# A change to a kernel

A Trainium2 kernel in raw Bass. Each change is traced through the code before it is run; then its result is given, and at the end why.

## The inputs

From the reference program:

~~~python
D_MODEL = 1024
BATCH = 1
SEQ = 1024
DEPTH = 2
DEC_BATCH = 8
DEC_SEQ = 4
PAST_LEN = 2048
PAGE_SIZE = 128
N_MIXERS = 2
N_MLA_LAYERS = (DEPTH + 1) // 2
N_RWKV_LAYERS = DEPTH // 2
N_META = 16
D_FF = 4 * D_MODEL
RMS_EPS = 1e-6
NEG_INF = -1e30
MLA_HEADS = 8
QK_NOPE = 128
QK_ROPE = 64
V_HEAD = 128
Q_LORA = 3 * D_MODEL // 8
KV_LORA = D_MODEL // 4
ROPE_THETA = 10000.0
ATTN_SCALE = (QK_NOPE + QK_ROPE) ** -0.5
Q_BLOCK = 128
RWKV_HEAD = 64
RWKV_HEADS = D_MODEL // RWKV_HEAD
DECAY_LORA = 64
AAA_LORA = 64
GATE_LORA = 128
GN_EPS = 64e-5
kernel_name = 'mla_rwkv7_hybrid_step'
~~~

The reference program's inputs, by name, type and shape:

~~~text
x_prompt: float32 [1, 1024, 1024]
x_sample: float32 [8, 4, 1024]
cache_kv_latent: float32 [1, 160, 128, 256]
cache_k_rope: float32 [1, 160, 128, 64]
state_wkv: float32 [1, 8, 16, 64, 64]
state_shift: float32 [1, 8, 1024]
page_table: int32 [8, 16]
meta_tokens: float32 [16, 1024]
norm_mix: float32 [2, 1024]
norm_ffn: float32 [2, 1024]
norm_final: float32 [1024]
mla_w_qkv_a: float32 [1, 1024, 704]
mla_q_a_norm: float32 [1, 384]
mla_kv_a_norm: float32 [1, 256]
mla_w_q_b: float32 [1, 384, 1536]
mla_w_kv_b: float32 [1, 256, 2048]
mla_w_o: float32 [1, 1024, 1024]
rwkv_mu: float32 [1, 6, 1024]
rwkv_w_r: float32 [1, 1024, 1024]
rwkv_w_k: float32 [1, 1024, 1024]
rwkv_w_v: float32 [1, 1024, 1024]
rwkv_w_o: float32 [1, 1024, 1024]
rwkv_decay_w0: float32 [1, 1024]
rwkv_decay_w1: float32 [1, 1024, 64]
rwkv_decay_w2: float32 [1, 64, 1024]
rwkv_a_w0: float32 [1, 1024]
rwkv_a_w1: float32 [1, 1024, 64]
rwkv_a_w2: float32 [1, 64, 1024]
rwkv_g_w1: float32 [1, 1024, 128]
rwkv_g_w2: float32 [1, 128, 1024]
rwkv_k_k: float32 [1, 1024]
rwkv_k_a: float32 [1, 1024]
rwkv_r_k: float32 [1, 16, 64]
rwkv_ln_w: float32 [1, 1024]
rwkv_ln_b: float32 [1, 1024]
ffn_w_up: float32 [2, 1024, 4096]
ffn_w_down: float32 [2, 4096, 1024]
~~~

## The kernel

This version passes the check below. Parts that the changes do not touch are left out, as marked.

~~~python
from contextlib import ExitStack
import concourse.bass as bass
from concourse import mybir
F32 = mybir.dt.float32
F32R = mybir.dt.float32r
I32 = mybir.dt.int32
ALU = mybir.AluOpType
ACT = mybir.ActivationFunctionType
AX = mybir.AxisListType.X
P = 128
D = 1024
KT = D // P
NMETA, SEQ = 16, 1024
NP = NMETA + SEQ
DB, DS = 8, 4
ND = DB * DS
T = NP + ND
PIECES = [(0, 384), (384, 384), (768, T - 768)]
# ... lines 19 to 33 left out
RH, RN = 16, 64
# ... lines 35 to 44 left out
R_MIX, R_FFN, R_FIN, R_MU, R_DW0, R_AW0, R_KK, R_KA, R_RK, R_QN, R_KVN, R_SHIFT = 0, 2, 4, 5, 11, 12, 13, 14, 15, 16, 17, 18
NROW = R_SHIFT + DB
def columns(*parts):
    at, out = 0, {}
# ... lines 49 to 55 left out
class Tally:
    def __init__(self, sem, n=0):
        self.sem, self.n, self.i, self.step, self.start = sem, n, None, 0, 0
    def enter(self, i, step):
        self.i, self.step, self.start = i, step, self.n
    def leave(self, reps, name="", ring=1):
        assert self.step % ring == 0
        assert self.n - self.start == self.step, f"{name} step is {self.n - self.start}"
        self.i, self.n = None, self.start + reps * self.step
    def value(self, back=0):
        v = self.n - back
        return v if self.i is None or not self.step else self.i * self.step + v
    def add(self, ins, by=1):
        ins.then_inc(self.sem, by)
        self.n += by
        return ins
    def expect(self, by=1):
        self.n += by
class Fill:
    def __init__(self, eng, banks, filled, drained):
        self.eng, self.banks, self.filled, self.drained = eng, banks, Tally(filled), drained
    def bank(self, free=False, ahead=0):
        n = self.filled.n + ahead
        if n >= len(self.banks) and not free:
            self.eng.wait_ge(self.drained, self.filled.value(len(self.banks) - 1 - ahead))
        return self.banks[n % len(self.banks)]
    def done(self, ins):
        self.filled.add(ins)
# ... lines 84 to 86 left out
    def __init__(self, sem, per=1):
        self.sem, self.per, self.tally = sem, per, None
    def wait(self, eng, chunk, n=None):
# ... lines 90 to 92 left out
        self.eng, self.banks, self.filled, self.drained = eng, banks, filled, Tally(drained)
    def bank(self):
        self.eng.wait_ge(self.filled, self.drained.value(-1))
        return self.banks[self.drained.n % len(self.banks)]
class Lane:
    def __init__(self, eng, order):
        self.eng, self.order, self.last = eng, Tally(order), None
    def do(self, ins, tally=None):
        self.last = self.order if tally is None else tally
        self.last.add(ins)
    def settle(self):
        self.eng.wait_ge(self.last.sem, self.last.value())
def program(nc, A, O):
    ctx = ExitStack()
    with ctx:
        def sb(name, shape, dt=F32):
            return ctx.enter_context(nc.sbuf_tensor(name, shape, dt))
        def sem(name):
            return ctx.enter_context(nc.semaphore(name))
# ... lines 112 to 115 left out
        hT = sb("hT", [P, KT, T])
        table = sb("table", [P, NTABLE])
        prm = sb("prm", [P, KT, NROW])
# ... lines 119 to 166 left out
        nT = c(KT, T)
# ... lines 168 to 227 left out
        lora = g(T)
        gate = g(T)
        DX = g(KT, T)
# ... lines 231 to 233 left out
        w_mu = g(KT, P)
        stage = [g(NT * 256) for _ in range(2)]
        w_wa = stage[1][:, 0:KT * P].rearrange("p (k n) -> p k n", k=KT)
        w_g = std[:, 0:KT * P].rearrange("p (k n) -> p k n", k=KT)
        shift_out = stage[1][0:9, KT * P:KT * P + D]
# ... lines 239 to 306 left out
        a_filled, a_drained = sem("a_filled"), sem("a_drained")
        v_filled, v_drained = sem("v_filled"), sem("v_drained")
        act_order, dve_order = sem("act_order"), sem("dve_order")
        mark = {}
        in_s, rows_s, zero_s = sem("tables_loaded"), sem("rows_loaded"), sem("zeroed")
        sq_s, norm_s = sem("squares_ready"), sem("normed_ready")
# ... lines 313 to 319 left out
        gather_s = sem("pages_gathered")
        wv_s, wo_s, narrow_s = sem("w_v_loaded"), sem("w_o_loaded"), sem("narrow_waits")
        up_s = [sem(f"w_up_loaded{i}") for i in range(2)]
        dn_s = [sem(f"w_down_loaded{i}") for i in range(2)]
# ... lines 324 to 330 stand in the diff
        whi_s, wlo_s = sem("w_mix_rounded"), sem("w_mix_split")
        wb_used, wl_s, stg_s = sem("w_mix_used"), sem("w_lora_loaded"), [sem(f"staged_stored{i}") for i in range(2)]
        rk_in, v_in, z_out = Beat(sem("r_k_loaded"), 32), [Beat(sem(f"v_loaded{i}"), 16) for i in range(2)], Beat(sem("z_stored"), 16)
        scaled_b, gn_b = Beat(sem("outputs_scaled")), Beat(sem("outputs_normed"))
# ... lines 335 to 355 left out
        h_d = nc.dram_tensor("hidden_scratch", (P, KT * T), F32).ap()
        def meet(eng, here):
            here.add(eng.drain())
            here.n += 4
            eng.wait_ge(meet_s, here.n)
        def arrive(eng, here):
            here.add(eng.drain())
# ... lines 363 to 365 left out
        def _(pe):
            here = Tally(meet_s)
            ra = Fill(pe, BA, a_filled, a_drained)
            rv = Fill(pe, BV, v_filled, v_drained)
# ... lines 370 to 376 left out
            def turn(out, src, rows):
                return pe.transpose(out, src, ident[0:rows, 0:rows])
# ... lines 379 to 393 left out
            def added(layer, out_product, between=None):
                for p in range(3):
# ... lines 396 to 399 left out
                    for k in range(KT):
                        if (p, k) == (2, KT - 1):
                            last = ra.bank()
# ... lines 403 to 409 left out
            def normed():
                norm_t.expect(3)
                pe.wait_ge(norm_s, norm_t.n)
# ... lines 413 to 426 left out
            def norm_piece(scratch, n, p):
                at, w = PIECES[p]
                sq_t.expect()
                pe.wait_ge(sq_s, sq_t.n)
                b = ra.bank()
                for k in range(n):
                    ins = mm(b[:, 0:w], ones, scratch[:, k, at:at + w], k == 0, k == n - 1)
                ra.done(ins)
# ... lines 435 to 454 left out
            for p in range(3):
                norm_t.expect()
                pe.wait_ge(norm_s, norm_t.n)
# ... lines 458 to 474 left out
            pe.wait_ge(norm_s, norm_t.n)
# ... lines 476 to 483 left out
            pe.wait_ge(norm_s, norm_t.n)
            meet(pe, here)
            with pe.Fori(0, H // 2) as i:
# ... lines 487 to 498 left out
                for hh in range(2):
# ... lines 500 to 519 left out
                    if hh == 1:
                        wkv_t.add(pe.drain())
# ... lines 522 to 598 left out
            def values(n, turned_at):
# ... lines 600 to 607 left out
                pe.drain().then_inc(page_used, 1)
# ... lines 609 to 662 left out
            def feed(layer, between):
# ... lines 664 to 669 left out
                def pair(par, between=None):
                    lo_t.expect()
                    pe.wait_ge(hi_s, lo_t.value())
                    for n, (at, w) in enumerate(PIECES):
                        pe.wait_ge(nlo_s, split_at + n + 1)
                        for k in range(2):
                            cols = slice(k * P, (k + 1) * P)
# ... lines 677 to 682 left out
                    for n, (at, w) in enumerate(PIECES):
                        pe.wait_ge(u_s, u_t.value(4 - 2 * n))
                        for k in range(KT):
                            cols = slice(k * P, (k + 1) * P)
# ... lines 687 to 704 left out
            def sums_of(scratch, p, ks, b):
                at, w = PIECES[p]
                sq_t.expect()
# ... lines 708 to 711 left out
            def norm_1(n, k):
                if (n, k) == (1, KT - 1):
                    mark["norm1"] = ra.filled.n
                    ra.done(sums_of(nT, 0, range(KT), ra.bank()))
                if (n, k) == (2, 3):
                    ra.done(sums_of(nT, 1, range(KT), ra.bank()))
            feed(0, norm_1)
            arrive(pe, here)
            last = ra.bank()
            sums_of(nT, 2, range(0, 4), last)
            ra.done(sums_of(nT, 2, range(4, KT), last))
            mark["normed1"] = norm_t.n
            norm_t.expect(3)
            wbu_t, xu_t = Tally(wb_used), Tally(xm_used)
            def through(tally):
                tally.add(pe.drain())
            def lora_sums(b, weights, acts, p, first, last):
                at, w = PIECES[p]
# ... lines 730 to 752 stand in the diff
                pair = [ra.bank(ahead=1), ra.bank(free=True)][::-1]
                ends = []
                for k in range(4):
                    for z in range(2):
                        rows, ct = slice(z * RN, (z + 1) * RN), 4 * half + k
                        ends.append(mm(pair[z][:, k * w:(k + 1) * w], w_lora[rows, ct * P:(ct + 1) * P], lc[rows, 0:w], True, True))
# ... lines 759 to 769 left out
            def key_scales(c, w):
                inv_b.wait(pe, c)
                pair = [rv.bank(ahead=1), rv.bank(free=True)][::-1]
                ends = []
                for k in range(4):
                    for z in range(2):
                        rows, ct = slice(z * RN, (z + 1) * RN), 4 * (k // 2) + 2 * z + k % 2
                        ends.append(mm(pair[z][:, k * w:(k + 1) * w], mix("head_rows")[rows, ct * P:(ct + 1) * P], kn_sum[rows, 0:w], True, True))
                for ins in ends[-2:]:
                    rv.done(ins)
            def big(m, token_major, between=None):
                for blk in range(4):
                    hi, lo = w_hi[blk % 2], w_lo[blk % 2]
                    pe.wait_ge(wlo_s, 4 * m + blk + 1)
                    for p, (at, w) in enumerate(PIECES):
                        if between is not None:
                            between(blk, p)
                        if blk == 0:
                            pe.wait_ge(xlo_s, 3 * m + p + 1)
                        if token_major:
                            for tiles in [(3 * p, 3 * p + 1), (3 * p + 2,)] if p < 2 else [(6, 7), (8,)]:
                                b = ra.bank()
                                for u, t in enumerate(tiles):
                                    rows = slice(t * P, t * P + (P if t < 8 else TAIL))
                                    out = b[0:rows.stop - rows.start, u * 256:(u + 1) * 256]
                                    for k in range(KT):
                                        mm(out, x_hi[:, k, rows], hi[:, k, :], k == 0, False)
                                        mm(out, x_hi[:, k, rows], lo[:, k, :], False, False)
                                        ins = mm(out, x_lo[:, k, rows], hi[:, k, :], False, k == KT - 1)
                                ra.done(ins)
                        else:
                            for m_ in range(2):
                                cols = slice(m_ * P, (m_ + 1) * P)
                                b = ra.bank()
                                for k in range(KT):
                                    mm(b[:, 0:w], hi[:, k, cols], x_hi[:, k, at:at + w], k == 0, False)
                                    mm(b[:, 0:w], hi[:, k, cols], x_lo[:, k, at:at + w], False, False)
                                    ins = mm(b[:, 0:w], lo[:, k, cols], x_hi[:, k, at:at + w], False, k == KT - 1)
                                ra.done(ins)
                        if blk == 3:
# ... lines 810 to 816 stand in the diff
                b = ra.bank()
                lora_sums(b, w_g, nT, p, True, False)
                ra.done(lora_sums(b, w_mu, DX, p, False, True))
            big(1, False)
            def first_chunk(blk, p):
                if (blk, p) == (1, 0):
# ... lines 823 to 825 left out
                if (blk, p) == (2, 0):
                    key_sums(0, P)
                if (blk, p) == (2, 2):
                    key_scales(0, P)
            big(2, True, first_chunk)
            meet(pe, here)
            mark["chunks_a"], mark["chunks_v"] = ra.filled.n, rv.filled.n
            def turn_b_k(c, w):
                bk_b.wait(pe, c)
                for src in (Bt, Kt):
                    for half in range(2):
                        b = ra.bank()
                        for k in range(4):
                            ins = turn(b[0:w, k * P:(k + 1) * P], src[:, 4 * half + k, 0:w], P)
# ... lines 840 to 843 left out
            def turn_bonus(w, summed_at):
                apart(a_drained, ra.filled.value(ra.filled.n - summed_at))
                b = ra.bank(free=ra.filled.n - summed_at <= 3)
                ra.done(turn(b[0:w, 0:P], bonus_rows[:, 0:w], P))
# ... lines 848 to 1061 left out
            def seen_by(ct, n):
                cols = both[ct // 4][:, (ct % 4) * 2 * w:(ct % 4 + 1) * 2 * w]
# ... lines 1064 to 1104 left out
            def change(n):
                b = rv.bank()
                for ct in range(8):
                    for z, rows in enumerate(halves_of):
                        cols = slice((2 * ct + z) * RN, (2 * ct + z + 1) * RN)
# ... lines 1110 to 1152 left out
            def final(n, k):
# ... lines 1154 to 1156 left out
                if group == 0:
                    pe.wait_ge(v_drained, mark["last_adds1"] + KT)
                if group == 1:
                    pe.wait_ge(v_drained, mark["last_adds1"] + 2 * KT)
# ... lines 1161 to 1166 left out
        def _(sp):
            here = Tally(meet_s)
            in_t, rows_t, wa_t, out_t = Tally(in_s), Tally(rows_s), Tally(wa_s), Tally(out_s)
            def load(dst, src, tally):
                tally.add(sp.dma_start(dst, src), 16)
# ... lines 1172 to 1214 left out
            def gather(first, n):
                with sp.Fori(0, n) as j:
# ... lines 1217 to 1220 left out
                    for dst, src in ((at[:, 0:KVL], src_l), (at[:, KVL:], src_r)):
                        sp.dma_start(dst, src).then_inc(gather_s, 16)
            sp.wait_ge(a_drained, mark["latents"] + NQ + 1)
# ... lines 1224 to 1232 left out
            sp.wait_ge(out_s, out_t.n)
# ... lines 1234 to 1250 left out
            w = A["mla_w_o"][0].rearrange("(k p) n -> p k n", p=P)
# ... lines 1252 to 1256 left out
            def feed_weights(layer):
                wu = A["ffn_w_up"][layer].rearrange("(k p) n -> p k n", p=P)
                wd = A["ffn_w_down"][layer].rearrange("(g k p) n -> p g k n", p=P, k=2)
# ... lines 1260 to 1275 left out
                with sp.Fori(0, NG // 2 - 1) as i:
                    for par in range(2):
                        up_t[par].enter(i, 16)
                        dn_t[par].enter(i, 16)
                        sp.wait_ge(lo_s, i * 4 + layer * 2 * NG + 2 * par + 2)
                        group((i + 1) * 2 + par, par)
# ... lines 1282 to 1302 stand in the diff
                load(rc, r_d[bass.ds(c, 1)].rearrange("a p k t -> p (a k) t"), rk_t)
                load(kc, k_d[bass.ds(c, 1)].rearrange("a p k t -> p (a k) t"), rk_t)
            mixe_t, mixw_t = Tally(mixe_s), Tally(mixw_s)
# ... lines 1306 to 1311 stand in the diff
                        sp.wait_ge(stg_s[par], 4 * 64)
                    load_r_k(0)
                    load(w_lora[0:64, :], A["rwkv_decay_w2"][0], mixe_t)
                    load(w_lora[64:P, :], A["rwkv_a_w2"][0], mixe_t)
# ... lines 1316 to 1322 stand in the diff
            load_v(0, 0)
            bonus_b.wait(sp, 0)
            load_r_k(1)
            load_v(1, 1)
            load(w_gate, A["rwkv_g_w2"][0], mixw_t)
            load(lnw, A["rwkv_ln_w"][0].partition_broadcast(P), mixw_t)
            load(lnb, A["rwkv_ln_b"][0].partition_broadcast(P), mixw_t)
# ... lines 1330 to 1336 left out
            for dst, src in [(rc, r_d), (kc, k_d)]:
                load(dst[:, :, 0:TAIL], src[8, :, :, 0:TAIL], rk_t)
            z_b.wait(sp, 6)
            load(vt[0][0:TAIL, :], v_d[8, 0:TAIL, :], v_t[0])
            def load_state(n):
                src = A["state_wkv"][0, n].rearrange("(c z) v k -> z v c k", z=2)
                for z in range(2):
                    load(states[n][z * RN:(z + 1) * RN], src[z], st_t[n // 2])
            def by_sample(dst, first, rows):
                for n in range(DB):
                    at = 32 * (n % 4) + first
                    load(dst[n // 4][at:at + DS, :], rows[NMETA + DS * n:NMETA + DS * (n + 1), :], tok_t)
            tok_t, wo2_t, hid_t = Tally(tok_s), Tally(wo2_s), Tally(hid_s)
            w = A["rwkv_w_o"][0].rearrange("(k p) n -> p k n", p=P)
# ... lines 1351 to 1353 left out
            sp.wait_ge(v_drained, mark["tail_masked"])
# ... lines 1355 to 1362 left out
            sp.wait_ge(a_drained, mark["tail_seen"])
# ... lines 1364 to 1369 left out
            sp.wait_ge(a_drained, mark["tail_solved"])
# ... lines 1371 to 1378 left out
            sp.wait_ge(a_drained, mark["states_out"])
# ... lines 1380 to 1391 left out
            sp.wait_ge(out_s, out_t.n)
        @block.gpsimd
        def _(pool):
# ... lines 1395 to 1419 left out
            def store_block(n):
                par, blk, t = n % 2, n % 4, stg_t[n % 2]
                pool.wait_ge(a_drained, mark["blocks"][n])
                if n >= 8:
                    src = stage[par].rearrange("p (t n) -> p t n", n=256)
                    cols = slice(blk * 256, (blk + 1) * 256)
# ... lines 1426 to 1524 left out
            def store_state(dst, state, n):
                pool.wait_ge(a_drained, mark["state_turns"][n])
# ... lines 1527 to 1538 left out
        def _(act):
            here = Tally(meet_s)
            lane = Lane(act, act_order)
            ring = Drain(act, BA, a_filled, a_drained)
            sq_t, norm_t, max_t = Tally(sq_s), Tally(norm_s), Tally(max_s)
            def take(dst, rows, cols, view=None):
                b = ring.bank()[0:rows, 0:cols]
                lane.do(act.copy(dst, b if view is None else view(b)), ring.drained)
            def norm(src, scratch, n, adds=None):
                for i, (at, w) in enumerate(PIECES):
                    if adds is not None:
                        act.wait_ge(v_drained, adds + KT * (i + 1))
                    lane.do(act.activation(scratch[:, 0:n, at:at + w], src[:, 0:n, at:at + w], ACT.Square), sq_t)
                if norm_t.n:
                    act.wait_ge(norm_s, norm_t.n)
# ... lines 1554 to 1577 left out
            act.wait_ge(v_drained, 3)
# ... lines 1579 to 1581 left out
            act.wait_ge(v_drained, 7)
# ... lines 1583 to 1587 left out
            act.wait_ge(v_drained, 10)
# ... lines 1589 to 1592 left out
            act.wait_ge(v_drained, mark["down"] + 9)
# ... lines 1594 to 1596 left out
            act.wait_ge(norm_s, 3)
# ... lines 1598 to 1600 left out
            act.wait_ge(norm_s, 6)
# ... lines 1602 to 1611 left out
            with act.Fori(0, H // 2) as i:
                ring.drained.enter(i, 2 * (8 + ATT_A))
                exp_t.enter(i, 2 * NQ)
                for hh in range(2):
# ... lines 1616 to 1625 left out
                    def turn(n_):
                        q = Q_ORDER[n_]
                        for j in range(0, q + 1, 4):
                            n = min(4, q + 1 - j)
                            take(pT[n_ % 2][0:QT, j * QT:(j + n) * QT], QT, n * QT)
# ... lines 1631 to 1675 left out
            def feed(layer):
                adds, seen_n = mark[f"adds{layer}"], norm_t.n
                def squares_at(p, ks):
                    at, w = PIECES[p]
                    act.wait_ge(v_drained, adds + KT * p + ks.stop)
                    lane.do(act.activation(n32_at(layer, p)[:, ks, :], hT[:, ks, at:at + w], ACT.Square), sq_t)
                def round_piece(n):
                    at, w = PIECES[n]
                    act.wait_ge(norm_s, seen_n + n + 1)
# ... lines 1685 to 1706 left out
                act.wait_ge(norm_s, seen_n)
# ... lines 1708 to 1737 left out
                u_t.expect(4)
            feed(0)
            arrive(act, here)
            adds_at = mark["last_adds0"]
            def squares_at(p, ks):
                at, w = PIECES[p]
                act.wait_ge(v_drained, adds_at + KT * p + ks.stop)
                lane.do(act.activation(nT[:, ks, at:at + w], hT[:, ks, at:at + w], ACT.Square), sq_t)
            act.wait_ge(norm_s, norm_t.n)
            squares_at(0, slice(0, KT))
            squares_at(1, slice(0, KT))
            deviations_of(KT, 0)
            squares_at(2, slice(0, 4))
            squares_at(2, slice(4, KT))
            deviations_of(KT, 1)
            deviations_of(KT, 2)
            norm_t.expect(3)
            wb_t = [Tally(s) for s in wb_s]
            def round_weights(n):
                par = n % 2
                wb_t[par].expect(16)
                act.wait_ge(wb_s[par], wb_t[par].n)
                act.activation(w_hi[par][:, :, :], w_raw[par][:, :, :], ACT.Copy).then_inc(whi_s, 1)
            def round_mixed(m, p):
                at, w = PIECES[p]
# ... lines 1763 to 1778 stand in the diff
                for half in range(2):
                    for dst, row in ((sw, R_DW0), (rate, R_AW0)):
                        b = ring.bank()
                        for k in range(4):
                            ct = 4 * half + k
                            ins = act.activation(dst[:, ct, 0:w], b[:, k * w:(k + 1) * w], ACT.Sigmoid,
                                                 bias=prm[:, ct, row:row + 1])
                        lane.do(ins, ring.drained)
                        if half == 1:
                            signal(act.drain(), sw_b if dst is sw else rate_b)
            def lora_columns(c, w):
                signal(act.copy(lc[:, 0:w], lora[:, bass.ds(c * P, w)]), lc_b)
# ... lines 1791 to 1796 left out
            def decays(c, w, last=False):
                cum_b.wait(act, c)
                act.activation(pinc[:, :, 0:w], cum[:, :, 0:w], ACT.Exp, scale=-W_SCALE)
                if not last:
# ... lines 1801 to 1805 left out
            def diagonals(c, ma):
                m_b.wait(act, c)
                for i in range(4):
                    rows = slice(32 * i, 32 * i + 32)
                    act.copy(DD[rows, :].rearrange("p (h w) -> p h w", h=RH),
                             ma[rows, :].rearrange("p (h w) -> p h w", h=RH)[:, :, 32 * i:32 * i + 32])
                signal(act.drain(), diag_b)
            def diagonals_tail():
# ... lines 1814 to 1816 left out
                signal(act.drain(), diag_b)
            def spread_tail():
# ... lines 1819 to 1822 left out
                act.drain().then_inc(xt_tail_s, 1)
# ... lines 1824 to 1829 left out
            def bonus_factors(par, w):
                take(coef[par][0:w, 0:RH].rearrange("p (j g z) -> p g j z", j=2, g=4), w, P,
                     lambda b: b.rearrange("p (g n) -> p g n", g=4)[:, :, 0:4].rearrange("p g (j z) -> p g j z", j=2))
                signal(act.drain(), coef_b)
# ... lines 1834 to 1860 left out
            def take_w_64():
                b = ring.bank()
                lane.do(act.copy(XW6[64:P, :], b[64:P, :]), ring.drained)
            def take_x_64():
                b = ring.bank()
                lane.do(act.copy(heads(XT, P)[0:64, :, 64:P], heads(b[:, :], 64)[0:64, :, :]), ring.drained)
# ... lines 1867 to 1884 left out
            def z_to_store(c):
# ... lines 1886 to 1888 left out
                signal(act.drain(), zt_b)
            def chunk(c, par, finish=True, prepare=True, wn=P):
# ... lines 1891 to 1935 left out
                signal(act.drain(), y_b)
# ... lines 1937 to 1954 left out
            for n in range(12):
                m, blk, par = n // 4, n % 4, n % 2
# ... lines 1957 to 1961 left out
                for p, (at, w) in enumerate(PIECES):
# ... lines 1963 to 1970 left out
                        if n >= 1:
                            act.wait_ge(wb_used, n)
                        round_weights(n + 1)
# ... lines 1974 to 1979 stand in the diff
                    for at, w in PIECES:
                        b = ring.bank()
                        lane.do(act.activation(gate[:, at:at + w], b[:, 0:w], ACT.Sigmoid), ring.drained)
# ... lines 1983 to 2004 left out
            for dst in (P1_tail, SA_tail, Y[0]):
                for half in range(2):
                    take(dst[0:TAIL, half * 512:(half + 1) * 512], TAIL, 512)
            signal(act.drain(), y_b)
# ... lines 2009 to 2038 left out
        def _(dve):
            here = Tally(meet_s)
            lane = Lane(dve, dve_order)
            ring = Drain(dve, BV, v_filled, v_drained)
            norm_t = Tally(norm_s)
            def take(dst, rows, cols, view=None):
                b = ring.bank()[0:rows, 0:cols]
                lane.do(dve.tensor_copy(dst, b if view is None else view(b)), ring.drained)
            def norm_piece(src, dst, n, row, seen, at, w):
                seen.expect()
                dve.wait_ge(a_drained, seen.n)
                lane.do(dve.reciprocal(std[:, at:at + w], std[:, at:at + w]))
                lane.settle()
                for k in range(n):
                    ins = dve.scalar_tensor_tensor(out=dst[:, k, at:at + w], in0=src[:, k, at:at + w],
                                                   scalar=prm[:, k, row:row + 1], in1=std[:, at:at + w],
                                                   op0=ALU.mult, op1=ALU.mult)
                lane.do(ins, norm_t)
            def norm(src, dst, n, row, at_mark):
                seen = Tally(a_drained, at_mark)
                for at, w in PIECES:
                    norm_piece(src, dst, n, row, seen, at, w)
            def add_hidden(k, at, w):
                b = ring.bank()
                lane.do(dve.tensor_tensor(hT[:, k, at:at + w], hT[:, k, at:at + w], b[:, 0:w], ALU.add), ring.drained)
# ... lines 2064 to 2073 left out
            for p in range(3):
                norm_piece(hT, nT, KT, R_MIX, Tally(a_drained, mark["norm0"][p]), *PIECES[p])
# ... lines 2076 to 2095 left out
            for p in range(3):
                norm_piece(cq, cq, 3, R_QN, Tally(a_drained, mark["norm_q"][p]), *PIECES[p])
            meet(dve, here)
            max_t, prob_t, exp_t = Tally(max_s), Tally(prob_s), Tally(exp_s)
            with dve.Fori(0, H // 2) as i:
# ... lines 2101 to 2112 left out
                for hh in range(2):
                    for at, w in PIECES:
                        take(kn[hh][:, at:at + w], P, w)
                    def maxima(n_):
                        q, pr, st = Q_ORDER[n_], probs[n_ % 3], stat[0:QT, n_ % 3]
                        for j in range(0, q + 1, 4):
                            n = min(4, q + 1 - j)
                            b = ring.bank()
                            last = j + n == q + 1
# ... lines 2122 to 2197 left out
            def feed(layer):
# ... lines 2199 to 2201 left out
                def scaled(p):
                    at, w = PIECES[p]
                    dve.wait_ge(a_drained, mark[f"feed_norm{layer}"] + p + 1)
# ... lines 2205 to 2236 left out
                u_t.add(dve.drain(), 4)
                seen = Tally(a_drained, mark[f"feed{layer}"])
                def activations():
                    for at, w in PIECES:
                        for k in range(2):
                            r = relu[(seen.n - mark[f"feed{layer}"]) % 4][:, 0:w]
                            seen.expect()
                            dve.wait_ge(a_drained, seen.value())
# ... lines 2245 to 2250 left out
                with dve.Fori(0, NG // 2 - 1) as i:
                    ring.drained.enter(i, 48)
                    seen.enter(i, 12)
                    u_t.enter(i, 12)
                    lane.order.enter(i, 24)
# ... lines 2256 to 2261 left out
                    seen.leave(NG // 2 - 1)
                    u_t.leave(NG // 2 - 1)
                    lane.order.leave(NG // 2 - 1, "dve feed order")
# ... lines 2265 to 2273 left out
            seen = Tally(a_drained, mark["norm1"])
            for k in range(4):
                add_hidden(k, *PIECES[2])
            norm_piece(hT, nT, KT, R_MIX + 1, seen, *PIECES[0])
# ... lines 2278 to 2305 stand in the diff
                if m > 0:
                    dve.wait_ge(xm_used, 3 * m - 3 + p + 1)
                for k in range(KT):
                    ins = dve.scalar_tensor_tensor(out=x_mix[:, k, at:at + w], in0=DX[:, k, at:at + w], scalar=prm[:, k, R_MU + row:R_MU + row + 1],
                                                   in1=nT[:, k, at:at + w], op0=ALU.mult, op1=ALU.add)
                ins.then_inc(xm_s, 1)
            def split_mixed(m, p):
# ... lines 2313 to 2325 stand in the diff
                    dve.tensor_tensor(w_mu[:, :, :], w_g[:, :, :], prm[:, :, R_MU + 5:R_MU + 6].broadcast_to([P, KT, P]), ALU.mult).then_inc(mu_s, 1)
            def signal(ins, beat):
                lane.do(ins, beat.tally)
            def wide(row, w):
                return prm[:, :, row:row + 1].broadcast_to([P, 8, w])
# ... lines 2331 to 2334 left out
            def clamp(c, w):
                b = ring.bank()
                lane.do(dve.tensor_scalar(kn_sum[:, 0:w], b[:, 0:w], 1e-24, None, ALU.max), ring.drained)
                signal(dve.drain(), clamp_b)
            def sums(c, w, last=False):
                t = slice(0, w)
                sw_b.wait(dve, c)
                if last:
# ... lines 2343 to 2346 left out
                else:
# ... lines 2348 to 2351 left out
                    signal(dve.tensor_tensor(cum[:, :, t], cum[:, :, t], mid[:, 0:8].unsqueeze(2).broadcast_to([P, 8, w]),
# ... lines 2353 to 2385 left out
            def masked(dst, heads, table, n):
                for z in range(2):
                    b = ring.bank()
                    lane.do(dve.tensor_tensor(dst.rearrange("p (h z w) -> p h z w", h=heads, z=2)[:, :, z, :],
                                              b[:, 0:heads * n].rearrange("p (h w) -> p h w", h=heads),
                                              table.unsqueeze(1).broadcast_to([P, heads, n]), ALU.mult), ring.drained)
            def before_keys(c, ma):
                for d in range(2):
                    masked(ma[:, d * 1024:(d + 1) * 1024], 4, mix("below"), P)
                signal(dve.drain(), m_b)
            def masked_tail(dst, heads, table, n):
                for z in range(2):
                    b = ring.bank()
                    lane.do(dve.tensor_tensor(dst.rearrange("p (h z w) -> p h z w", h=heads, z=2)[:, :, z, :],
                                              b[0:TAIL, 0:heads * n].rearrange("p (h w) -> p h w", h=heads),
                                              table.unsqueeze(1).broadcast_to([TAIL, heads, n]), ALU.mult), ring.drained)
            def before_keys_tail():
                for d in range(2):
                    masked_tail(M_tail[:, d * 8 * TAIL:(d + 1) * 8 * TAIL], 4, mix("tail_below", TAIL), TAIL)
                signal(dve.drain(), m_b)
# ... lines 2406 to 2410 left out
            def level_16(d):
                b = ring.bank()
                lane.do(dve.tensor_tensor(heads(W4[:, 0:512], 64), heads(b[:, :], 64),
                                          mix("siblings_16").unsqueeze(1).broadcast_to([P, 8, 64]), ALU.mult), ring.drained)
# ... lines 2415 to 2495 left out
            def gated(c, w, out):
# ... lines 2497 to 2501 left out
                signal(dve.drain(), z_b)
# ... lines 2503 to 2507 left out
            def new_half(d):
# ... lines 2509 to 2511 left out
                lane.do(dve.tensor_tensor(new, b[:, :].rearrange("p (k w) -> p k w", k=4),
                                          halves.unsqueeze(1).broadcast_to([P, 4, P]), ALU.mult), ring.drained)
# ... lines 2514 to 2566 left out
            signal(dve.drain(), ka_b)
# ... lines 2568 to 2598 left out
            dve.drain().then_inc(s_done, 1)
# ... lines 2600 to 2608 left out
            def new_state(n):
                b = ring.bank()
                change = b[:, :].rearrange("p (k n) -> p k n", n=RN)
                if n == 0:
                    new, end = state_0, NMETA - 1
                    for z in range(2):
                        rows = slice(z * RN, (z + 1) * RN)
                        ins = dve.tensor_tensor(new[rows], change[rows], S[rows, :, z * RN:(z + 1) * RN], ALU.add)
                else:
                    new, end = states[n - 1], NMETA + DS * n - 1
# ... lines 2619 to 2621 left out
                lane.do(dve.tensor_tensor(new, new, pinc[:, :, end:end + 1].broadcast_to([P, 8, RN]), ALU.mult), sn_t)
            new_state(0)
            variances(8, TAIL)
            new_state(1)
            new_state(2)
            scale_outputs(8, TAIL, Y[0])
# ... lines 2628 to 2634 stand in the diff
                w = P if t < 8 else TAIL
                dve.wait_ge(fin_std, t + 1)
                lane.do(dve.reciprocal(fin[0:w, t, 4:5], fin[0:w, t, 3:4]))
                lane.settle()
                for half, (drained, banks) in enumerate(((a_drained, BA), (v_drained, BV))):
                    cols = slice(half * 512, (half + 1) * 512)
                    dve.scalar_tensor_tensor(out=yout[0:w, t, cols], in0=banks[(mark["tiles"][t][half] - 1) % 4][0:w, 0:512],
                                             scalar=fin[0:w, t, 4:5], in1=w_fin[0:w, cols], op0=ALU.mult, op1=ALU.mult).then_inc(drained, 1)
                dve.drain().then_inc(tile_out, 1)
# ... lines 2644 to 2649 left out
_INS = ["x_prompt", "x_sample", "cache_kv_latent", "cache_k_rope", "state_wkv", "state_shift", "page_table",
        "meta_tokens", "norm_mix", "norm_ffn", "norm_final", "mla_w_qkv_a", "mla_q_a_norm", "mla_kv_a_norm",
        "mla_w_q_b", "mla_w_kv_b", "mla_w_o", "rwkv_mu", "rwkv_w_r", "rwkv_w_k", "rwkv_w_v", "rwkv_w_o",
        "rwkv_decay_w0", "rwkv_decay_w1", "rwkv_decay_w2", "rwkv_a_w0", "rwkv_a_w1", "rwkv_a_w2", "rwkv_g_w1",
        "rwkv_g_w2", "rwkv_k_k", "rwkv_k_a", "rwkv_r_k", "rwkv_ln_w", "rwkv_ln_b", "ffn_w_up", "ffn_w_down"]
_OUTS = [("y_prompt", (1, SEQ, D)), ("y_sample", (DB, DS, D)), ("lat_p", (1, 1, NP, KVL)), ("rope_p", (1, 1, NP, ROPE)),
         ("lat_s", (1, DB, DS, KVL)), ("rope_s", (1, DB, DS, ROPE)), ("wkv_p", (1, 1, RH, RN, RN)),
         ("shift_p", (1, 1, D)), ("wkv_s", (1, DB, RH, RN, RN)), ("shift_s", (1, DB, D))]
def constants():
# ... lines 2659 to 2662 left out
        at, n = TABLE[name] if name in TABLE else MIXTAB[name]
# ... lines 2664 to 2666 left out
    row, col = p[:, None], p[None, :]
# ... lines 2668 to 2695 left out
    half = ROPE // 2
# ... lines 2697 to 2705 left out
    arrays, ins, outs = {}, {}, {}
# ... lines 2707 to 2711 left out
        ins[name] = nc.dram_tensor("in_" + name, a.shape, mybir.dt.from_np(a.dtype), kind="ExternalInput").ap()
# ... lines 2713 to 2717 left out
~~~

## The check

Each version is built for the chip and then run in the instruction-level simulator with its race detector on. The run must end, and the outputs must be finite and agree with the reference within bounds. A version can fail by a data race, a semaphore race, a deadlock, NaN or inf, wrong values, a read of memory that it has not written, or a refusal by the build. The simulator fills memory that was never written with NaN and refuses most reads of bytes that still belong to an earlier tile.

## Change 1, to the kernel above

~~~diff
--- before.py
+++ after.py
@@ -324,7 +324,7 @@
         u_s, hi_s, lo_s = sem("u_ready"), sem("weights_rounded"), sem("weights_split")
         nhi_s, nlo_s = sem("normed_rounded"), sem("normed_split")
         pages = ctx.enter_context(nc.sbuf_tensor("pages", [1, DB * NPG], I32))
-        hid_s = sem("hidden_stored")
+        hid_s, put_s = sem("hidden_loaded"), [sem(f"hidden_stored{p}") for p in range(3)]
         xm_s, xm_used = sem("mixed_ready"), sem("mixed_used")
         wb_s = [sem(f"w_mix_loaded{i}") for i in range(2)]
         dx_s, xhi_s, xlo_s, mu_s, lora_used = sem("differences"), sem("mixed_rounded"), sem("mixed_split"), sem("weights_by_mu"), sem("lora_weights_used")
@@ -730,23 +730,6 @@
                 for k in range(KT):
                     ins = mm(b[:, 0:w], weights[:, k, :], acts[:, k, at:at + w], first and k == 0, last and k == KT - 1)
                 return ins
-            pe.wait_ge(wl_s, 32)
-            three = []
-            for p in range(3):
-                pe.wait_ge(norm_s, mark["normed1"] + p + 1)
-                three.append(ra.bank(ahead=p))
-                lora_sums(three[p], w_wa, nT, p, True, False)
-            pe.wait_ge(mu_s, 1)
-            for p in range(3):
-                pe.wait_ge(dx_s, p + 1)
-                ra.done(lora_sums(three[p], w_mu, DX, p, False, True))
-            pe.drain().then_inc(lora_used, 1)
-            mark["shift"] = ra.filled.n
-            for half in range(2):
-                b = ra.bank()
-                for k in range(4):
-                    ins = turn(b[0:9, k * P:(k + 1) * P], nT[:, 4 * half + k, NP - 1:T:DS], P)
-                ra.done(ins)
             mark["blocks"] = []
             def rates(c, w, half):
                 lc_b.wait(pe, c)
@@ -810,7 +793,27 @@
                             through(xu_t)
                     through(wbu_t)
                     mark["blocks"].append(ra.filled.n)
-            big(0, False)
+            def low_rank(blk, p):
+                if (blk, p) != (1, 0):
+                    return
+                pe.wait_ge(wl_s, 32)
+                three = []
+                for p in range(3):
+                    pe.wait_ge(norm_s, mark["normed1"] + p + 1)
+                    three.append(ra.bank(ahead=p))
+                    lora_sums(three[p], w_wa, nT, p, True, False)
+                pe.wait_ge(mu_s, 1)
+                for p in range(3):
+                    pe.wait_ge(dx_s, p + 1)
+                    ra.done(lora_sums(three[p], w_mu, DX, p, False, True))
+                pe.drain().then_inc(lora_used, 1)
+                mark["shift"] = ra.filled.n
+                for half in range(2):
+                    b = ra.bank()
+                    for k in range(4):
+                        ins = turn(b[0:9, k * P:(k + 1) * P], nT[:, 4 * half + k, NP - 1:T:DS], P)
+                    ra.done(ins)
+            big(0, False, low_rank)
             pe.wait_ge(wl_s, 48)
             pe.wait_ge(mu_s, 2)
             for p in range(3):
@@ -1282,21 +1285,25 @@
                         up_t[par].leave(NG // 2 - 1, "up")
                         dn_t[par].leave(NG // 2 - 1, "down")
             feed_weights(0)
+            def store_hidden(p):
+                at, w = PIECES[p]
+                load(h_d.rearrange("p (k t) -> p k t", k=KT)[:, :, at:at + w], hT[:, :, at:at + w], Tally(put_s[p]))
+            for p in range(2):
+                sp.wait_ge(v_drained, mark["last_adds0"] + KT * (p + 1))
+                store_hidden(p)
             meet(sp, here)
-            load(h_d, hT[:, :, :].rearrange("p k t -> p (k t)"), Tally(hid_s))
             wl_t = Tally(wl_s)
-            for dst, name in [(w_wa[:, :, 0:64], "rwkv_decay_w1"), (w_wa[:, :, 64:P], "rwkv_a_w1")]:
-                load(dst, A[name][0].rearrange("(k p) n -> p k n", p=P), wl_t)
             wb_t = [Tally(s) for s in wb_s]
             def load_block(n):
                 wd = A[("rwkv_w_r", "rwkv_w_k", "rwkv_w_v")[n // 4]][0].rearrange("(k p) n -> p k n", p=P)
                 load(w_raw[n % 2], wd[:, :, n % 4 * 256:(n % 4 + 1) * 256], wb_t[n % 2])
             load_block(0)
+            store_hidden(2)
+            for dst, name in [(w_wa[:, :, 0:64], "rwkv_decay_w1"), (w_wa[:, :, 64:P], "rwkv_a_w1")]:
+                load(dst, A[name][0].rearrange("(k p) n -> p k n", p=P), wl_t)
             load_block(1)
-            sp.wait_ge(a_drained, mark["shift"] + 2)
-            load(O["shift_p"][0], shift_out[0:1, :], out_t)
-            load(O["shift_s"][0], shift_out[1:9, :], out_t)
             sp.wait_ge(norm_s, mark["normed1"] + 3)
+            sp.wait_ge(wl_s, 32)
             load(w_g, A["rwkv_g_w1"][0].rearrange("(k p) n -> p k n", p=P), wl_t)
             rk_t, v_t, st_t = Tally(rk_in.sem), [Tally(v.sem) for v in v_in], [Tally(t) for t in st_in]
             def load_r_k(c):
@@ -1306,6 +1313,10 @@
             for n in range(2, 12):
                 sp.wait_ge(wb_used, n - 1)
                 load_block(n)
+                if n == 2:
+                    sp.wait_ge(a_drained, mark["shift"] + 2)
+                    load(O["shift_p"][0], shift_out[0:1, :], out_t)
+                    load(O["shift_s"][0], shift_out[1:9, :], out_t)
                 if n == 9:
                     sp.wait_ge(xm_s, 9)
                     for par in range(2):
@@ -1316,7 +1327,8 @@
                     load(mix_early, A["mixtable"][:, 0:NEARLY], mixe_t)
                     load(mix_late, A["mixtable"][:, NEARLY:NMIXTAB], mixe_t)
             sp.wait_ge(out_s, out_t.n)
-            sp.wait_ge(hid_s, 16)
+            for p in range(3):
+                sp.wait_ge(put_s[p], 16)
             meet(sp, here)
             def load_v(c, par):
                 load(vt[par], v_d[bass.ds(c, 1)].rearrange("a p d -> p (a d)"), v_t[par])
@@ -1763,16 +1775,16 @@
                 act.wait_ge(xm_s, 3 * m + p + 1)
                 act.activation(x_hi[:, :, at:at + w], x_mix[:, :, at:at + w], ACT.Copy).then_inc(xhi_s, 1)
             round_weights(0)
-            act.wait_ge(hid_s, 16)
-            round_mixed(0, 0)
-            round_mixed(0, 1)
-            for at, w in PIECES:
-                b = ring.bank()
-                act.activation(lora[0:64, at:at + w], b[0:64, 0:w], ACT.Tanh)
-                lane.do(act.copy(lora[64:P, at:at + w], b[64:P, 0:w]), ring.drained)
-            for half in range(2):
-                take(shift_out[:, half * 512:(half + 1) * 512], 9, 512)
-            round_mixed(0, 2)
+            for p in range(3):
+                act.wait_ge(put_s[p], 16)
+                round_mixed(0, p)
+            def low_rank_out():
+                for at, w in PIECES:
+                    b = ring.bank()
+                    act.activation(lora[0:64, at:at + w], b[0:64, 0:w], ACT.Tanh)
+                    lane.do(act.copy(lora[64:P, at:at + w], b[64:P, 0:w]), ring.drained)
+                for half in range(2):
+                    take(shift_out[:, half * 512:(half + 1) * 512], 9, 512)
             def signal(ins, beat):
                 ins.then_inc(beat.sem, 1)
             def both_rates(c, w):
@@ -1974,6 +1986,8 @@
                     first_chunk(n, p)
                     if blk == 3 and m < 2 and p > 0:
                         round_mixed(m + 1, p - 1)
+                if n == 0:
+                    low_rank_out()
                 if blk == 3 and m < 2:
                     round_mixed(m + 1, 2)
                 if n == 3:
@@ -2278,28 +2292,19 @@
             for k in range(4, KT):
                 add_hidden(k, *PIECES[2])
             arrive(dve, here)
-            for at, w in PIECES[1:]:
-                norm_piece(hT, nT, KT, R_MIX + 1, seen, at, w)
-            dve.wait_ge(wl_s, 32)
-            for half, row in ((0, 1), (1, 4)):
-                cols = slice(64 * half, 64 * half + 64)
-                ins = dve.tensor_tensor(w_mu[:, :, cols], w_wa[:, :, cols], prm[:, :, R_MU + row:R_MU + row + 1].broadcast_to([P, KT, 64]), ALU.mult)
-            ins.then_inc(mu_s, 1)
-            lane.settle()
-            for at, w in PIECES:
+            def ahead(p):
+                at, w = PIECES[p]
                 first = max(at, 1)
+                lane.settle()
                 ins = dve.tensor_tensor(DX[:, :, first:at + w], nT[:, :, first - 1:at + w - 1], nT[:, :, first:at + w], ALU.subtract)
-                if at == 0:
+                if p == 0:
                     ins = dve.tensor_scalar(DX[:, :, 0:1], nT[:, :, 0:1], -1.0, None, ALU.mult)
-                if at + w == T:
+                if p == 2:
                     lane.do(ins)
                     lane.settle()
                     ins = dve.tensor_tensor(DX[:, :, NP:T:DS], prm[:, :, R_SHIFT:NROW], nT[:, :, NP:T:DS], ALU.subtract)
                 ins.then_inc(dx_s, 1)
-            dve.drain().then_inc(dve_order, 1)
-            lane.order.expect()
-            lane.last = lane.order
-            lane.settle()
+                dve.wait_ge(dx_s, p + 1)
             def mixed(m, p):
                 at, w = PIECES[p]
                 row = (0, 2, 3)[m]
@@ -2313,13 +2318,30 @@
                 at, w = PIECES[p]
                 dve.wait_ge(xhi_s, 3 * m + p + 1)
                 dve.tensor_tensor(x_lo[:, :, at:at + w], x_mix[:, :, at:at + w], x_hi[:, :, at:at + w].bitcast(F32), ALU.subtract).then_inc(xlo_s, 1)
+            ahead(0)
+            mixed(0, 0)
+            norm_piece(hT, nT, KT, R_MIX + 1, seen, *PIECES[1])
+            split_mixed(0, 0)
+            ahead(1)
+            mixed(0, 1)
+            norm_piece(hT, nT, KT, R_MIX + 1, seen, *PIECES[2])
+            split_mixed(0, 1)
+            ahead(2)
+            mixed(0, 2)
+            split_mixed(0, 2)
+            dve.wait_ge(wl_s, 32)
+            for half, row in ((0, 1), (1, 4)):
+                cols = slice(64 * half, 64 * half + 64)
+                ins = dve.tensor_tensor(w_mu[:, :, cols], w_wa[:, :, cols], prm[:, :, R_MU + row:R_MU + row + 1].broadcast_to([P, KT, 64]), ALU.mult)
+            ins.then_inc(mu_s, 1)
             for m in range(3):
-                mixed(m, 0)
-                mixed(m, 1)
-                split_mixed(m, 0)
-                mixed(m, 2)
-                split_mixed(m, 1)
-                split_mixed(m, 2)
+                if m > 0:
+                    mixed(m, 0)
+                    mixed(m, 1)
+                    split_mixed(m, 0)
+                    mixed(m, 2)
+                    split_mixed(m, 1)
+                    split_mixed(m, 2)
                 if m == 0:
                     dve.wait_ge(lora_used, 1)
                     dve.wait_ge(wl_s, 48)
@@ -2628,7 +2650,7 @@
             for n in range(3, DB + 1):
                 new_state(n)
             gated(8, TAIL, Y[0])
-            dve.wait_ge(hid_s, 16 + 32)
+            dve.wait_ge(hid_s, 32)
             feed(1)
             dve.wait_ge(fin_w, 16)
             def tokens_out(t):
~~~

### Trace

1. The hunks in order.
- Semaphores: `hid_s` is renamed, and `put_s[0..2]` is added.
- PE, first part: the low-rank block leaves its place before `big(0, False)`. It uses `wl_s`, `mu_s`, `dx_s`, `lora_used`, three BA banks plus two for the shift, and `mark["shift"]`.
- PE, second part: the block returns as `low_rank`, run at (blk, p) = (1, 0).
- SP: hT is stored in three pieces, two of them before the meet. The `w_wa` loads follow block 0, the `w_g` load gains `wl_s >= 32`, and the shift stores move to n == 2.
- SP, end of phase: the three `put_s` are awaited.
- ACT: each `round_mixed(0, p)` has its own `put_s[p]`, and `low_rank_out` is called at n == 0.
- DVE: norm, DX, `x_mix` and `x_lo` are interleaved by piece, and `w_mu` comes last. The drain on `dve_order` goes.
- DVE, tail: the wait 16 + 32 on `hid_s` becomes 32.

2. Early stores. Is piece p of hT final when SP reads it? SP waits `v_drained >= mark["last_adds0"] + KT * (p + 1)`, that is +8 and +16. ACT's `squares_at` uses the same threshold with `ks.stop` = 8 for pieces 0 and 1. The DVE adds still running are in columns 768 and up. Piece 2 is stored after `meet(sp, here)`, and DVE arrives by a drain after its adds k = 4..7. The stores and DVE's norm reads do not conflict, both being reads.

3. The `hid_s` values. The old store gave 16 and the reload 32 more. Now only the reload counts on `hid_s`, and DVE waits for 32. Each `put_s[p]` gets one DMA of 16 and waits of 16. SP awaits all three before its next meet, hence before the reload of `h_d`. Any waiter on `hid_s` in left-out lines cannot be seen; the printed ones agree.

4. Reuse of hT. ACT used to wait for the whole store before writing `x_hi`, so `x_hi` (or `x_lo`, written after `xhi_s`) probably lies over hT; the definitions are left out. Can `round_mixed(0, 0)` spoil hT columns that DVE still needs? It writes columns 0..383 after `xm_s >= 1`, following DVE's piece-0 norm. `norm_piece` for piece 1 reads 384..767, disjoint if both have the printed [KT, T] indexing. `round_mixed(0, 1)` needs `xm_s >= 2`, after norm 1, and piece 2 needs 3, after norm 2. `split_mixed(0, p)` waits `xhi_s >= p + 1`, so the same argument holds if `x_lo` is the alias.

5. Lost ordering through the meet. DVE formerly wrote DX and `x_mix` only after `wl_s >= 32`, which lay behind SP's meet. `arrive` does not wait, so `ahead(0)` can now write DX before other engines arrive. Who might still use feed buffers there? DVE has consumed the last adds of piece 2, k = 7, each after its `v_filled`. PE matmuls complete in program order by the Trainium skill's TensorE page, so its feed reads are finished. Weight rounding and splitting precede those matmuls through `hi_s` and `lo_s`. After the feed, PE and ACT touch only nT, hT and std, by piece. This ordering holds without the meet.

6. DVE read-after-write. The Trainium skill warns that the per-op DRAIN does not protect a same-engine read, so each read needs a wait or an explicit drain. `ahead(0)`: `lane.last` is `v_drained` of the last add, which is issued after norm 0 on the strict FIFO; its completion covers nT piece 0. `ahead(1)` and `ahead(2)` settle on `norm_s` after norms 1 and 2. DX's read of nT[first-1] takes one column of the previous piece, already normalised. In piece 2 the strided columns are rewritten after `lane.do(ins)` and `settle`. Then `dve.wait_ge(dx_s, p + 1)` precedes `mixed`, replacing the removed drain. `mixed` to `split_mixed` is closed by `xhi_s`, which ACT raises only after `xm_s`.

7. nT against PE and ACT. While DVE writes nT piece 1, PE may be summing piece 2. DVE's `seen` values are norm1+1, +2, +3; piece p's count comes after its PE sum and ACT deviation. The columns are disjoint, and `ahead(1)` reads none beyond 767.

8. SP weights. `w_wa` is 16 + 16 on `wl_s`. `w_g` lies in std, and its load waits `norm_s >= normed1 + 3` and `wl_s >= 32`. Could the third load's increments meet the wait of 32 early? No: `sp.wait_ge(wl_s, 32)` stands before that load. The wait for 48 then means all three.

9. PE banks. Block 0 fills 3 pieces x 2 = 6 banks. At blk 1, p 0, `ra.bank(ahead=p)` waits drained >= f-3, f-2, f-1, with f the fill count. ACT drains those six in n = 0 without needing more from PE. Then come three fills and two shift fills, `mark["shift"]` = f + 3, and block 1 starts. ACT takes 6, then 5 in `low_rank_out`, then n = 1: the same order. `mark["blocks"][0]` = f now precedes the low-rank fills, consistent with ACT. `low_rank`'s inner loop rebinds only its own p.

10. Deadlock. ACT's `round_weights(0)` needs block 0, loaded before SP's later waits. `round_mixed(0, p)` needs `put_s` and `xm_s`. DVE reaches `mu_s` after `xhi_s >= 3`, without PE's block work. SP reaches `load_block(1)` before waiting for `norm_s`, so `round_weights(1)` can run. PE's `wlo_s >= 2` needs that and a splitter in left-out lines. `low_rank` then needs `wl_s` 32, `mu_s` 1 and `dx_s` 3, all reachable. DVE waits `lora_used`, which does not wait on `mu_s` 2. No cycle appears.

11. stage[1]. `w_wa` takes columns 0..1023 and `shift_out` 1024..2047. Block 0 goes to stage[0] if staging follows par = n % 2. ACT writes stage[1] at n = 1, after `low_rank_out`. PE's reads of `w_wa` precede those fills, and DVE's reads precede `mu_s` 1. Can ACT overwrite `shift_out` before its DMA? That wait would be in lines 1957 to 1961, left out. The relative order on `out_t` is unchanged. SP reaches the stores after `wb_used >= 1` and shift+2, both reached before ACT's n = 1, so a wait at n = 1 on `out_s` cannot cycle. A wait placed earlier could, but no printed line shows one.

12. `w_mu`: the second write needs `lora_used >= 1`, given by PE's drain after the first use, and `wl_s >= 48`. PE waits `mu_s` 2 after `big(0)`. ACT's gate drain stays after n == 3. The order matches.

13. Weighing. No printed line yields a fault. The riskiest new access is ACT writing `x_hi` piece by piece over hT while DVE still normalises; `act.wait_ge(put_s[p], 16)` with `act.wait_ge(xm_s, 3 * m + p + 1)` closes it. The remaining risk is the unseen aliases and the `shift_out` wait. The forecast is a pass.

Verdict before the run: it passes the check (chance of passing: 80 in 100).

### Result

The version passed the check. It also gave the right result on a Trainium2 chip.

## Why change 1 passed

A near version failed with a semaphore race:

~~~text
SemaphoreRace: DVE (I-16309) waits for semaphore $176 w_lora_loaded >= 32, which can be met by SP (I-11753) (incremented it to 16), SP (I-11754) (incremented it to 32) and also by SP (I-11754) (incremented it to 32), SP (I-11757) (incremented it to 48): on hardware the wait may pass after either.
~~~

From that version to this one:

~~~diff
--- before.py
+++ after.py
@@ -1304,4 +1304,5 @@
             load_block(1)
             sp.wait_ge(norm_s, mark["normed1"] + 3)
+            sp.wait_ge(wl_s, 32)
             load(w_g, A["rwkv_g_w1"][0].rearrange("(k p) n -> p k n", p=P), wl_t)
             rk_t, v_t, st_t = Tally(rk_in.sem), [Tally(v.sem) for v in v_in], [Tally(t) for t in st_in]
~~~

The place most easily broken is the count on `wl_s`. Three loads add 16 each: the two into `w_wa`, reaching 32, and `w_g`, reaching 48. DVE and PE both wait for 32 and must see the first two landed.

In the near version `w_g` was issued after only `sp.wait_ge(norm_s, mark["normed1"] + 3)`. DVE produces the last of those norms in `norm_piece(hT, nT, KT, R_MIX + 1, seen, *PIECES[2])`, before its `dve.wait_ge(wl_s, 32)`, so they say nothing about the `w_wa` loads. The message names the result: 32 can be met by I-11753 and I-11754, or by I-11754 and I-11757.

The Trainium skill's DMA page gives the rule: a DMA's 16 comes from up to 16 engines finishing independently, and DMAs in flight sharing a semaphore can fill each other's count. A wait for 32 could then pass with part of `w_wa` missing.

`sp.wait_ge(wl_s, 32)` before the `w_g` load keeps the third set of increments out until the first two are complete. In the kernel before the change, SP's wait for `mark["shift"] + 2` did this: PE made the shift fills only after its own `pe.wait_ge(wl_s, 32)`. The change moved that wait below the `w_g` load.

The trace in hindsight. The forecast was right. Step 8 decided it: it asked whether the third load could meet the wait for 32 early and closed that with `sp.wait_ge(wl_s, 32)`. It did not say that the old protection, SP's wait on the shift fills, had moved. Step 2 is loose in "The DVE adds still running are in columns 768 and up": that holds for the second store, but during the first, which waits only for +8, the adds of piece 1 in columns 384 to 767 may still run. They are disjoint from the stored columns, so its conclusion stands. Step 11's "both reached before ACT's n = 1" holds: PE raises `wb_used` to 1 after block 0, and ACT drains the two shift banks in `low_rank_out` at n == 0. Steps 4, 10 and 11 rested on left-out lines: the alias of hT, the weight splitter, and the stage[1] wait. The pass shows no fault there in the simulator, and the chip run gave the right result.

To carry over. When a change moves a wait away from a DMA that shares a semaphore with earlier DMAs, check, for each wait on the earlier counts alone, that something still holds its issue until that wait has passed or those counts are complete, and that the wait left in place implies it.
